# A change to a kernel

A Trainium2 kernel in raw Bass. Each change is traced through the code before it is run; then its result is given, and at the end why.

## The inputs

From the reference program:

~~~python
D_MODEL = 1024
BATCH = 1
SEQ = 1024
DEPTH = 1
D_CONV_A = D_MODEL
D_CONV_B = D_MODEL
K_SHORT = 3
K_CONF = 31
D_IN = 3 * D_CONV_A + 2 * D_CONV_B + 2 * D_MODEL
N_GROUPS = 4
EXPERTS_PER_GROUP = 8
N_EXPERTS = N_GROUPS * EXPERTS_PER_GROUP
TOP_K = 2
D_EXPERT = D_MODEL // 2
BLOCK_ROWS = 128
RMS_EPS = 1e-6
LN_EPS = 1e-5
kernel_name = "hybrid_shortconv_conformer_hmoe_block"
_drawn_inputs = setup_inputs
def setup_inputs(seed: int = 0) -> dict:
    key = jax.random.key(seed)
    ks = jax.random.split(key, 24)
    D, L = D_MODEL, DEPTH
    def nrm(k, shape, scale):
        return jax.random.normal(k, shape, jnp.float32) * scale
    return {
        "x": nrm(ks[0], (BATCH, SEQ, D), 1.0),
        "c": nrm(ks[1], (BATCH, D), 1.0),
        "w_ada": nrm(ks[2], (L, D, 6 * D), 0.5 * D ** -0.5),
        "b_ada": nrm(ks[3], (L, 6 * D), 0.02),
        "g_norm1": 1.0 + nrm(ks[4], (L, D), 0.05),
        "w_in": nrm(ks[5], (L, D, D_IN), D ** -0.5),
        "conv_a": nrm(ks[6], (L, K_SHORT, D_CONV_A), K_SHORT ** -0.5),
        "w_a_out": nrm(ks[7], (L, D_CONV_A, D), D_CONV_A ** -0.5),
        "conv_b": nrm(ks[8], (L, K_CONF, D_CONV_B), K_CONF ** -0.5),
        "b_conv_b": nrm(ks[9], (L, D_CONV_B), 0.02),
        "ln_conv_g": 1.0 + nrm(ks[10], (L, D_CONV_B), 0.05),
        "ln_conv_b": nrm(ks[11], (L, D_CONV_B), 0.02),
        "w_b_out": nrm(ks[12], (L, D_CONV_B, D), D_CONV_B ** -0.5),
        "w_o": nrm(ks[13], (L, D, D), D ** -0.5),
        "g_norm2": 1.0 + nrm(ks[14], (L, D), 0.05),
        "w_router_g": nrm(ks[15], (L, D, N_GROUPS), D ** -0.5),
        "b_router_g": nrm(ks[16], (L, N_GROUPS), 0.01),
        "w_router_e": nrm(ks[17], (L, D, N_EXPERTS), D ** -0.5),
        "b_router_e": nrm(ks[18], (L, N_EXPERTS), 0.01),
        "w_gate": nrm(ks[19], (L, N_EXPERTS, D, D_EXPERT), D ** -0.5),
        "w_up": nrm(ks[20], (L, N_EXPERTS, D, D_EXPERT), D ** -0.5),
        "w_down": nrm(ks[21], (L, N_EXPERTS, D_EXPERT, D), D_EXPERT ** -0.5),
        "g_final": 1.0 + nrm(ks[22], (D,), 0.05),
    }
def setup_inputs(seed=0):
    import zlib
    import numpy as np
    out = dict(_drawn_inputs(seed))
    spreads = {}
    factors = {'b_conv_b': 8.0,
     'ln_conv_g': 6.513,
     'ln_conv_b': 8.0,
     'g_norm2': 3.245,
     'b_router_g': 8.0,
     'b_router_e': 6.962}
    for name, (base, spread) in spreads.items():
        noise = np.random.default_rng([zlib.crc32(name.encode()), seed]).standard_normal(out[name].shape)
        drawn = base * np.exp(spread * noise) if base else spread * noise
        out[name] = __import__('jax').numpy.asarray(drawn.astype(out[name].dtype))
    for name, factor in factors.items():
        out[name] = (out[name] * factor).astype(out[name].dtype)
    return out
~~~

## The kernel

This version passes the check below. Parts that the changes do not touch are left out, as marked.

~~~python
from contextlib import ExitStack
import numpy as np
import concourse.bass as bass
from concourse import mybir
F32 = mybir.dt.float32
F32R = mybir.dt.float32r
I32 = mybir.dt.int32
ALU = mybir.AluOpType
ACT = mybir.ActivationFunctionType
AX_X = mybir.AxisListType.X
P = 128
RMS_EPS = 1e-6
# ... lines 13 to 21 left out
PS_SLOT = [0, 1, 2, 3, 0, 1, 2]
ROW_CONV_A, ROW_BIAS_B, ROW_LN_G, ROW_LN_B, ROW_G1, ROW_SH, ROW_SC, ROW_C = 31, 34, 35, 36, 37, 38, 39, 40
N_ROWS = 41
# ... lines 25 to 29 left out
CREDIT_DOWN = 2
def slab_turn(n):
    j = n - 8 * NK
    slot = j % 3
    before = [8 * NK - 4, 8 * NK - 1, 8 * NK - 2][j] if j < 3 else n - 3
    return slot, 8 * W_PER_ROUND[slot] + j // 3, before
def encoder_block(nc, x, c, w_ada, b_ada, g_norm1, w_in, conv_a, w_a_out, conv_b, b_conv_b, ln_g, ln_b,
                  w_b_out, w_o, g_norm2, w_rg, b_rg, w_re, b_re, w_gate, w_up, w_down, g_final, out):
    S, D = x.shape
    KT = D // P
    NT = S // P
    H = S // 2
    KB, KA = conv_b.shape[0], conv_a.shape[0]
    PAD_B, PAD_A = KB // 2, KA // 2
    NG = w_rg.shape[1]
    NE = w_re.shape[1]
    EPG = NE // NG
    F = w_gate.shape[2]
    FT = F // P
    PAIRS = 2 * S
    NBLK = PAIRS // P + NE
    NR = NG + NE
    assert D == S == 1024 and KT == 8 and NT == 8 and F == 512 and NBLK % 2 == 0
    with ExitStack() as ctx:
        base = (nc.sbuf_base + 63) // 64 * 64
        def at(name, offset, shape, dtype):
            return nc.alloc_sbuf_tensor_at(name, shape, dtype, offset=base + offset)
        T4 = 4 * D
        oA, oAl, oB, oBl = 0, 8 * T4, 16 * T4, 24 * T4
        oW = 32 * T4
        oS = oW + 9 * T4
        oR = oS + 4 * T4
        oM = oR + 4 * T4
# ... lines 63 to 84 left out
        rows = at("rows", oR, [P, 4, D], F32)
        GT1, SH2, A2, GT2 = range(4)
        top = [oM]
        def small(name, shape, dtype=F32):
# ... lines 89 to 96 left out
        ident = small("ident", [P, P])
        ones = small("ones", [P, P])
# ... lines 99 to 103 left out
        sig_c = small("sig_c", [P, KT])
        ss = small("ss", [P, NT])
        rstd = small("rstd", [P, NT])
        msq, root, newt = small("msq", [P, NT]), small("root", [P, NT]), small("newton", [P, NT])
        assert base + top[0] <= nc.sbuf_usable_end, (base + top[0], nc.sbuf_usable_end)
        junk3 = at("junk3", oW, [P, D], F32)
        h2 = at("h2", oW + T4, [P, 2, D], F32)
        w_r = at("w_r", oW + 3 * T4, [P, KT, NR], F32)
        b_r = at("b_r", oW + 3 * T4 + 2048, [P, NR], F32)
        logits = at("logits", oW + 3 * T4 + 4096, [P, NT, NR], F32)
        tri = at("tri", oW + 3 * T4 + 8192, [P, P], F32)
        onesr = ones
        ro = [oW + 3 * T4 + 8192 + 512]
        def rt(name, shape, dtype=F32):
# ... lines 118 to 124 stand in the diff
        thr = rt("thr", [P, NT])
        blk_no = rt("blk_no", [P, NBLK])
        gsm = rt("gsm", [P, 8, NT])
        oh_g = rt("oh_g", [P, NT, NG])
        tg = rt("tg", [P, NT, NG])
        te = rt("te", [P, NT, EPG])
        le = rt("le", [P, NT, EPG])
        oh_k = rt("oh_k", [P, 2, NT, EPG])
        big = rt("big", [P, NT, NE])
# ... lines 134 to 153 stand in the diff
        C8 = 2 * D
        e_raw = at("e_raw", 0, [P, NCH, C8], F32)
# ... lines 156 to 176 stand in the diff
        d_a = dram("d_short", [D, S])
        d_g = [dram("d_gate_a", [D, S]), dram("d_gate_b", [D, S])]
# ... lines 179 to 186 stand in the diff
        s_rows_in, s_g2_in, s_wr_in = sem("bias_rows_in"), sem("gfin_in"), sem("router_in")
        st_full = [sem(f"stream_full{i}") for i in range(4)]
        st_free = [sem(f"stream_free{i}") for i in range(4)]
# ... lines 190 to 205 left out
        s_ohi, s_olo = sem("wo_hi"), sem("wo_lo")
        pe_o, s_x1, s_ss3, s_r3, s_h2 = sem("pe_o"), sem("x1_ready"), sem("ssq3"), sem("rstd3"), sem("h2_ready")
        sp_x1, sp_h2, s_h2T, s_h2Tc, s_lg, s_lgev = (sem("x1_spilled"), sem("h2_spilled"), sem("h2T_ps"), sem("h2T_sb"),
# ... lines 209 to 215 stand in the diff
        s_xz, xg_full = sem("xg_zeroed"), [sem("xg_full0"), sem("xg_full1")]
        t_done, xThi, xTlo = sem("xT_done"), sem("xT_hi_done"), sem("xT_lo_done")
# ... lines 218 to 225 stand in the diff
        s_msq, s_root = sem("mean_square"), sem("root")
        s_lnv, s_lnr = sem("ln_var"), sem("ln_root")
        block = ctx.enter_context(nc.Block())
# ... lines 229 to 238 left out
        def load_tile(sp, m, src):
            if m >= 4:
                sp.wait_ge(st_free[m % 4], m // 4)
            sp.dma_start(tile(m), src).then_inc(st_full[m % 4], 16)
# ... lines 243 to 253 left out
        def _(sp):
            def held(s, value):
                sp.wait_ge(s, value)
                sp.sem_inc(sp_step, 1)
# ... lines 258 to 277 left out
            def load_slab(n):
                slot, _, before = slab_turn(n)
# ... lines 280 to 298 left out
            load_tile(sp, M_G2, g_norm2.partition_broadcast(P).rearrange("p a n -> p (a n)"))
            for k in range(KT):
                load_tile(sp, M_WO + k, w_o[k * P:(k + 1) * P, :])
            for i in range(NT):
                load_tile(sp, M_XR + i, x[i * P:(i + 1) * P, :])
                if i == 0:
                    sp.wait_ge(pe_slab, n0 + 2 * KT + CREDIT_SLAB)
                    sp.dma_start(w_r[:, :, 0:NG], w_rg.rearrange("(k p) n -> p k n", p=P)).then_inc(s_wr_in, 16)
# ... lines 307 to 346 stand in the diff
            g = nc.gpsimd
            steps = [0]
            def step(ins):
                steps[0] += 1
                ins.then_inc(s_fill, 1)
                pool.wait_ge(s_fill, steps[0])
            def held(s, value):
                pool.wait_ge(s, value)
                pool.sem_inc(p_step, 1)
            g.memset(ones[:], 1.0)
            g.memset(mean_w[:], 1.0 / D)
            step(g.memset(ident[:], 0.0))
            step(g.affine_select(out=ident[:], in_=ident[:], compare_op=ALU.not_equal, fill=1.0, base=0,
                                 pattern=[[-1, P]], channel_multiplier=1))
            g.memset(rows[:], 0.0).then_inc(s_const, 1)
            pool.wait_ge(s_const, 1)
            pool.wait_ge(s_cols, 2)
            with pool.Fori(0, KT) as ch:
                held(dve_evac, ch * 3 + (3 + CREDIT_DVE_EVAC))
                pool.dma_start(d_a[bass.ds(ch * P, P), :], conv_acc_a[:]).then_inc(sp_a, 16)
                for q in range(2):
                    held(act_evac, ch * 4 + (3 + q + CREDIT_ACT_EVAC))
                    pool.dma_start(d_g[q][bass.ds(ch * P, P), :], gate_st[:, q, :]).then_inc(sp_g[q], 16)
                for spilled, free in ((sp_a, a_free), (sp_g[0], g_free[0]), (sp_g[1], g_free[1])):
                    pool.wait_ge(spilled, ch * 16 + 16)
                    pool.sem_inc(free, 1)
            for j in range(KT):
# ... lines 374 to 376 left out
                pool.sem_inc(st_free[(M_GA + j) % 4], 1)
            pool.wait_ge(pe_slab, NK * KT + 2 * KT + CREDIT_SLAB)
            pool.wait_ge(w_lo_done, NK * KT + 2 * KT + CREDIT_SLAB)
            step(g.affine_select(out=tri[:], in_=ones[:], compare_op=ALU.is_gt, fill=0.0, base=0,
                                 pattern=[[1, P]], channel_multiplier=-1))
# ... lines 382 to 387 stand in the diff
            for i in range(NT):
                pool.wait_ge(s_x1, i + 1)
                pool.dma_start(d_x1[i * P:(i + 1) * P, :], tile(M_XR + i)).then_inc(sp_x1, 16)
                pool.wait_ge(s_h2, i + 1)
                pool.dma_start(d_h2[i * P:(i + 1) * P, :], h2[:, i % 2, :]).then_inc(sp_h2, 16)
                pool.wait_ge(sp_x1, 16 * (i + 1))
# ... lines 394 to 417 stand in the diff
            n_blk = pool.value_load(tab[0:1, NBLK:NBLK + 1], min_val=1, max_val=NBLK - 1)
            gather(0, 0, 1)
            gather(1, 1, 2)
            with pool.Fori(0, NBLK // 2) as pair:
                for s in range(2):
                    with pool.If(pair * 2 + s < n_blk):
# ... lines 424 to 434 stand in the diff
        @block.scalar
        def _(act):
# ... lines 437 to 441 left out
            a.activation(sig_c[:], cols[:, :, ROW_C], ACT.Sigmoid).then_inc(s_sigc, 1)
            for i in range(NT):
                wait_tile(act, M_X + i)
                a.activation(junk0[:], tile(M_X + i), ACT.Square, accum_out=ss[:, i:i + 1]).then_inc(s_ssq, 1)
                take_root(0, i)
                act.wait_ge(s_rstd, i + 1)
                a.activation(xn[:, i, :], tile(M_X + i), ACT.Copy, scale=rstd[:, i:i + 1]).then_inc(s_xn, 1)
                act.wait_ge(s_xn, i + 1)
                act.sem_inc(st_free[(M_X + i) % 4], 1)
            act.sem_inc(act_evac, CREDIT_ACT_EVAC)
# ... lines 452 to 517 left out
            for j in range(KT):
# ... lines 519 to 525 left out
                if j == 3:
                    act.wait_ge(s_bc, 4)
                    a.copy(rows[:, GT2, :], ps[:, 3, :]).then_inc(s_bcev, 1)
            for k in range(KT):
                wait_tile(act, M_WO + k)
                act.wait_ge(pe_slab, n0 + 2 * KT + CREDIT_SLAB)
                a.copy(B_hi[:, k, :], tile(M_WO + k)).then_inc(s_ohi, 1)
            def h2_copy(i):
# ... lines 534 to 536 left out
                a.copy(s2[:], ps[:, 2, :]).then_inc(s_h2Tc, 1)
            for i in range(NT):
                act.wait_ge(s_x1, i + 1)
                a.activation(junk3[:], tile(M_XR + i), ACT.Square, accum_out=ss[:, i:i + 1]).then_inc(s_ss3, 1)
# ... lines 541 to 543 left out
            h2_copy(NT - 1)
            act.wait_ge(s_e, 1)
# ... lines 546 to 567 stand in the diff
                        b = pair * 2 + s
                        for q in range(2):
                            act.wait_ge(e_full[4 + q], b * 16 + 16)
                            act.wait_ge(d_used, b * 2 + (q - 1 + CREDIT_DOWN))
                            a.copy(e_hi[:, 4 + q, :], e_raw[:, 4 + q, :]).then_inc(d_hi, 1)
                        act.wait_ge(gu0, b + 1)
                        a.activation(sg[:, 0, :], ps[:, 0, 0:F // 2], ACT.Sigmoid).then_inc(sgd, 1)
                        gu_split(0, b * 32 + 64, b * 4 + 1)
                        act.wait_ge(ht_ps, b * 2 + 1)
                        a.copy(hT_hi[:, 0:2, :], ps[:, 3, 0:2 * P]).then_inc(ht_hi, 1)
                        act.wait_ge(gu_used, b * 4 + 4)
                        a.activation(sg[:, 1, :], ps[:, 0, F:F + F // 2], ACT.Sigmoid).then_inc(sgd, 1)
                        gu_split(1, b * 32 + 64, b * 4 + 2)
                        act.wait_ge(ht_ps, b * 2 + 2)
                        a.copy(hT_hi[:, 2:4, :], ps[:, 3, 4 * P:6 * P]).then_inc(ht_hi, 1)
                        gu_split(2, b * 32 + 64, b * 4 + 3)
                        x_hi(1 - s, b + 3)
# ... lines 585 to 596 stand in the diff
            v = nc.vector
            steps = [0]
            def step(ins):
                steps[0] += 1
                ins.then_inc(dv, 1)
                dve.wait_ge(dv, steps[0])
            def held(s, value):
                dve.wait_ge(s, value)
                dve.sem_inc(dve_held, 1)
# ... lines 606 to 610 left out
            def rms(stage, i):
                n = stage * NT + i + 1
                m, r, t = msq[:, i:i + 1], rstd[:, i:i + 1], newt[:, i:i + 1]
                v.tensor_scalar(m, ss[:, i:i + 1], 1.0 / D, RMS_EPS, ALU.mult, ALU.add).then_inc(s_msq, 1)
# ... lines 615 to 802 left out
            for i in range(NT):
# ... lines 804 to 806 left out
                dve.sem_inc(ev2, 1)
                wait_tile(dve, M_XR + i)
                v.tensor_tensor(xt, s1[:], xt, ALU.add).then_inc(s_x1, 1)
# ... lines 810 to 813 left out
                if i >= 2:
                    dve.wait_ge(h2_free, i - 1)
                    dve.wait_ge(s_h2T, i - 1)
                hh = h2[:, i % 2, :]
                step(v.scalar_tensor_tensor(hh, xt, rstd[:, i:i + 1], rows[:, A2, :], ALU.mult, ALU.mult))
                v.tensor_tensor(hh, hh, rows[:, SH2, :], ALU.add).then_inc(s_h2, 1)
            logits_evac(NT - 2)
            logits_evac(NT - 1)
            dve.wait_ge(s_lgev, NT)
# ... lines 823 to 837 stand in the diff
            dve.sem_inc(s_e, 1)
            dve.wait_ge(s_exp, 1)
            step(v.tensor_reduce(row(1), tg[:], AX_X, ALU.add))
            step(v.reciprocal(row(1), row(1)))
            one_hot(oh_g[:], lg, row(0), iota_g[:], NG, tg[:])
            b4 = big[:].rearrange("p i (g e) -> p i g e", g=NG)
            step(v.tensor_tensor(b4, lexp.rearrange("p i (g e) -> p i g e", g=NG), bc(oh_g[:].unsqueeze(3), [P, NT, NG, EPG]), ALU.mult))
# ... lines 845 to 852 stand in the diff
            step(v.tensor_tensor(row(4), row(4), row(3), ALU.subtract))
# ... lines 854 to 861 stand in the diff
            dve.sem_inc(s_mask, 1)
            dve.wait_ge(s_exp, 2)
            step(v.tensor_scalar(row(6), row(5), 1.0, None, ALU.add))
            step(v.reciprocal(row(6), row(6)))
# ... lines 866 to 895 stand in the diff
                dve.wait_ge(gu_hi, value)
                v.tensor_tensor(e_lo[:, q, :], e_raw[:, q, :], e_hi[:, q, :].bitcast(F32), ALU.subtract).then_inc(gu_lo, 1)
            def x_lo(slot, value):
                dve.wait_ge(xThi, value)
                v.tensor_tensor(xT_lo[:, slot, :], ps[:, 1, :], xT_hi[:, slot, :].bitcast(F32), ALU.subtract).then_inc(xTlo, 1)
# ... lines 901 to 906 left out
            def h_lo(half, value):
                dve.wait_ge(ht_hi, value)
# ... lines 909 to 917 stand in the diff
                        b = pair * 2 + s
                        for q in range(2):
                            dve.wait_ge(d_hi, b * 2 + (q + 1))
                            v.tensor_tensor(e_lo[:, 4 + q, :], e_raw[:, 4 + q, :], e_hi[:, 4 + q, :].bitcast(F32),
                                            ALU.subtract).then_inc(d_lo, 1)
                        hidden(0, b * 2 + 1, b * 2 + 1, hd0)
                        h_lo(0, b * 2 + 1)
                        gu_split(0, b * 4 + 5)
                        hidden(1, b * 2 + 2, b * 2 + 2, hd1)
                        gu_split(1, b * 4 + 6)
                        h_lo(1, b * 2 + 2)
# ... lines 929 to 951 stand in the diff
            def three(dst, st_hi, st_lo, mv_hi, mv_lo, first, last):
                t.matmul(dst, st_hi, mv_hi, start=first, stop=False)
                t.matmul(dst, st_hi, mv_lo, start=False, stop=False)
                return t.matmul(dst, st_lo, mv_hi, start=False, stop=last)
            pe.wait_ge(s_fill, 2)
            pe.wait_ge(s_par, 16 * 8)
            for k in range(KT):
                last = t.transpose(ps[:, 2, k * N_ROWS:(k + 1) * N_ROWS], prow[0:N_ROWS, k * P:(k + 1) * P], ident[0:N_ROWS, 0:N_ROWS])
            last.then_inc(s_parT, 1)
            for i in range(NT):
# ... lines 962 to 964 left out
                for k in range(KT):
                    last = t.transpose(ps[:, i % 2, k * P:(k + 1) * P], xn[:, i, k * P:(k + 1) * P], ident[:])
                last.then_inc(s_xT, 1)
            pe.wait_ge(s_macc, 1)
            pe.wait_ge(s_const, 1)
            for q in range(2):
                for k in range(KT):
                    last = t.matmul(ps[:, 3, q * KT + k:q * KT + k + 1], macc1[:, q, k * P:(k + 1) * P], ones[:, 0:1], start=True, stop=True)
            last.then_inc(s_modc, 1)
            pe.sem_inc(pe_slab, CREDIT_SLAB)
            def slab_product(slot, dst, k_ready=None):
                for k in range(KT):
                    if k_ready is not None:
                        pe.wait_ge(k_ready, k + 1)
                    for h in range(2):
                        cols_h = slice(h * H, (h + 1) * H)
                        last = three(dst[:, cols_h], w_hi[:, slot, k * P:(k + 1) * P], w_lo[:, slot, k * P:(k + 1) * P],
# ... lines 982 to 1038 left out
            def h2_transpose(i):
# ... lines 1040 to 1044 left out
                for k in range(KT):
                    last = t.transpose(ps[:, 2, k * P:(k + 1) * P], h2[:, i % 2, k * P:(k + 1) * P], ident[:])
                last.then_inc(s_h2T, 1)
            def router(i):
# ... lines 1049 to 1054 left out
                for k in range(KT):
                    last = t.matmul(ps[:, 3, 0:NR], s2[:, k * P:(k + 1) * P], w_r[:, k, :], start=(k == 0), stop=(k == KT - 1))
                last.then_inc(s_lg, 1)
            pe.wait_ge(s_mlo, KT)
            for i in range(NT):
                pe.wait_ge(ev2, KT - 1 + i)
                for k in range(KT):
                    if i == 0:
                        pe.wait_ge(s_olo, k + 1)
                    for h in range(2):
                        ch_ = slice(h * H, (h + 1) * H)
                        last = three(ps[:, i % 2, ch_], A_hi[:, k, i * P:(i + 1) * P], A_lo[:, k, i * P:(i + 1) * P],
                                     B_hi[:, k, ch_], B_lo[:, k, ch_], k == 0, k == KT - 1)
                last.then_inc(pe_o, 1)
# ... lines 1069 to 1073 left out
            h2_transpose(NT - 1)
            router(NT - 1)
            pe.wait_ge(s_mask, 1)
# ... lines 1077 to 1083 stand in the diff
            def rows_transpose(slot):
                for k in range(KT):
                    last = t.transpose(ps[:, 1, k * P:(k + 1) * P], xg[:, slot, k * P:(k + 1) * P], ident[:])
                last.then_inc(t_done, 1)
            def hidden_transpose(half):
                for f in range(2):
                    last = t.transpose(ps[:, 3, half * 4 * P + f * P:half * 4 * P + (f + 1) * P], hid[:, half, f * P:(f + 1) * P], ident[:])
                last.then_inc(ht_ps, 1)
            def gate_up(half, slot, b):
                dst = ps[:, 0, half * F:(half + 1) * F].rearrange("p (w n) -> p w n", w=2)
                for q in range(4):
                    if half == 0:
                        pe.wait_ge(gu_lo, b * 4 + (q + 1))
                    for kk in range(2):
# ... lines 1098 to 1100 left out
                        last = three(dst, xT_hi[:, slot, k * P:(k + 1) * P], xT_lo[:, slot, k * P:(k + 1) * P],
# ... lines 1102 to 1145 left out
def kernel(**inputs):
# ... lines 1147 to 1160 left out
    S, D = arrays["in_x_dram"].shape
# ... lines 1162 to 1165 left out
~~~

## The check

Each version is built for the chip and then run in the instruction-level simulator with its race detector on. The run must end, and the outputs must be finite and agree with the reference within bounds. A version can fail by a data race, a semaphore race, a deadlock, NaN or inf, wrong values, a read of memory that it has not written, or a refusal by the build. The simulator fills memory that was never written with NaN and refuses most reads of bytes that still belong to an earlier tile.

## Change 1, to the kernel above

~~~diff
--- before.py
+++ after.py
@@ -118,7 +118,7 @@
             n = int(np.prod(shape[1:])) * 4
             t = at(name, ro[0], shape, dtype)
             ro[0] += (n + 31) // 32 * 32
-            assert ro[0] <= oS
+            assert ro[0] <= oS + T4
             return t
         iota_g = rt("iota_g", [P, NT, NG])
         iota_e = rt("iota_e", [P, NT, EPG])
@@ -134,20 +134,30 @@
         e_k = rt("e_k", [P, 2, NT, NE])
         mask = rt("mask", [P, NT, NE])
         cum = rt("cum", [P, NT + 1, NE])
-        nb_e = rt("nb_e", [P, NE])
-        pend = rt("pend", [P, 2, NE])
+        cnt_e = rt("cnt_e", [NE, 1])
+        cmp_nb = rt("cmp_nb", [NE, NT])
+        nb_e = rt("nb_e", [NE, 1])
+        nb_b = rt("nb_b", [NE, P])
+        tri_i = rt("tri_i", [P, P])
+        pend_e = rt("pend_e", [NE, 1])
+        cmp_b = rt("cmp_b", [NE, NBLK + 1])
         posf = rt("posf", [P, 2, NT])
-        cmp_nb = rt("cmp_nb", [P, NE, NT])
-        cmp_b = rt("cmp_b", [1, NBLK, NE])
+        blk_i = rt("blk_i", [P, 2, NT], I32)
+        blkf = rt("blkf", [P, 2, NT])
+        rowf = rt("rowf", [P, 2, NT])
+        tok1 = rt("tok1", [P, NT])
+        inv_b = rt("inv_b", [P, 2, NT, 2, NBLK])
+        oh_r = at("oh_r", oW, [P, 2, NT, P], F32)
+        iota_r = rt("iota_r", [P, P])
+        no_row = rt("no_row", [P, NBLK])
         tab = at("tab", oM, [1, 64], I32)
         posi = at("posi", oM + 256, [P, 2, NT], I32)
-        pair_id = at("pair_id", oM + 512, [P, NT, 2, 2], I32)
         w_tok = at("w_tok", oM + 768, [P, 2, NT], F32)
-        tabf = at("tabf", oM + 1024, [1, 64], F32)
-        idx_all = at("idx_all", oM + 1280, [P, NBLK + 2, 2], I32)
-        fill = at("fill", oM + 2048, [P, (NBLK + 2) * 2], I32)
+        idx_all = at("idx_all", oM + 1280, [P, NBLK + 2], I32)
+        w_all = at("w_all", oM + 1536, [P, NBLK], F32)
         g_idx = at("g_idx", oM + 2560, [P, 2], I32)
         s_idx = at("s_idx", oM + 2592, [P, 2], I32)
+        w_blk = at("w_blk", oM + 2624, [P, 2], F32)
         hT_hi = at("hT_hi", oM + 4224, [P, FT, P], F32R)
         hT_lo = at("hT_lo", oM + 4224 + 2048, [P, FT, P], F32R)
         NCH = 6
@@ -156,21 +166,16 @@
         e_hi = at("e_hi", NCH * 4 * C8, [P, NCH, C8], F32R)
         e_lo = at("e_lo", 2 * NCH * 4 * C8, [P, NCH, C8], F32R)
         oX = 3 * NCH * 4 * C8
-        xg = at("xg", oX, [P, 2, D], F32)
-        xT_hi = at("xT_hi", oX + 2 * T4, [P, 2, KT * P], F32R)
-        xT_lo = at("xT_lo", oX + 4 * T4, [P, 2, KT * P], F32R)
-        y_sb = at("y_sb", oX + 6 * T4, [P, 2, D], F32)
+        xT_hi = at("xT_hi", oX, [P, 2, KT * P], F32R)
+        xT_lo = at("xT_lo", oX + 2 * T4, [P, 2, KT * P], F32R)
+        y_sb = at("y_sb", oX + 4 * T4, [P, 2, D], F32)
+        xg = at("xg", oX + 6 * T4, [P, 2, D], F32)
         sg = at("sg", oX + 8 * T4, [P, 2, F // 2], F32)
         hid = at("hid", oX + 8 * T4 + 2048, [P, 2, F // 2], F32)
         assert oX + 8 * T4 + 4096 <= oR
-        NF = 3
-        f_y = [at("f_y0", 4 * 4 * C8, [P, 2, D], F32), at("f_y1", 5 * 4 * C8, [P, 2, D], F32),
-               at("f_y2", (NCH + 4) * 4 * C8, [P, 2, D], F32)]
-        f_x = at("f_x", (NCH + 5) * 4 * C8, [P, 2, D], F32)
-        f_x2 = at("f_x2", (2 * NCH + 4) * 4 * C8, [P, D], F32)
-        f_t = at("f_t", (2 * NCH + 4) * 4 * C8 + T4, [P, D], F32)
-        f_o = at("f_o", (2 * NCH + 5) * 4 * C8, [P, 2, D], F32)
-        f_xs = [f_x[:, 0, :], f_x[:, 1, :], f_x2[:]]
+        f_x = [at("f_x0", 4 * 4 * C8, [P, 4, D], F32), at("f_x1", (NCH + 4) * 4 * C8, [P, 4, D], F32)]
+        f_o = at("f_o", (2 * NCH + 4) * 4 * C8, [P, 4, D], F32)
+        f_junk = at("f_junk", oX, [P, D], F32)
         ps = ctx.enter_context(nc.psum_tensor("ps", [P, 4, S], F32))
         def dram(name, shape, dtype=F32):
             return nc.dram_tensor(name, shape, dtype, kind="Internal").ap()
@@ -179,8 +184,6 @@
         d_ma = dram("d_ma", [D, S])
         d_x1 = dram("d_x1", [S, D])
         d_h2 = dram("d_h2", [S, D])
-        d_y = dram("d_y", [PAIRS, D])
-        d_pos = dram("d_pos", [(NBLK + 2) * P, 2], I32)
         def sem(name):
             return ctx.enter_context(nc.semaphore(name))
         s_par, s_const, s_fill = sem("params_in"), sem("const_ready"), sem("const_steps")
@@ -209,7 +212,8 @@
                                                      sem("logits_ps"), sem("logits_sb"))
         s_exp, s_mask, s_rank, s_tab, s_pos = sem("exp_ready"), sem("mask_ready"), sem("rank_ps"), sem("tab_ready"), sem("pos_ready")
         s_e = sem("exp_in")
-        s_posd, s_tabin, s_dfill = sem("pos_stored"), sem("idx_in"), sem("pos_table_filled")
+        s_nb, s_start, s_pend, s_cmp, s_tabp = sem("blocks_ready"), sem("starts_ps"), sem("ends_ps"), sem("ends_cmp"), sem("tab_ps")
+        s_ohr, s_inv, s_w, s_yw = sem("one_hot_rows"), sem("inverse_ps"), sem("w_blk_ready"), sem("y_weighted")
         e_full = [sem(f"expert_full{i}") for i in range(NCH)]
         gu_hi, gu_lo, gu_used = sem("gu_hi"), sem("gu_lo"), sem("gu_used")
         d_hi, d_lo, d_used = sem("down_hi"), sem("down_lo"), sem("down_used")
@@ -218,8 +222,8 @@
         gu0, sgd, hd0, hd1, a_h = sem("gu0_done"), sem("sg_done"), sem("hid0_done"), sem("hid1_done"), sem("hid_half")
         ht_ps, ht_hi, ht_lo = sem("hT_ps"), sem("hT_hi_done"), sem("hT_lo_done")
         y_ev, y_st, h2_free, p_step, p_copy, moe_done = sem("y_evac"), sem("y_stored"), sem("h2_free"), sem("pool_step"), sem("pool_copy"), sem("moe_done")
-        f_full, f_free = [sem(f"f_full{i}") for i in range(NF)], sem("f_free")
-        f_s0, f_x2s, f_ssq, f_r, f_out, f_st = (sem("f_scaled"), sem("f_x2"), sem("f_ssq"), sem("f_rstd"), sem("f_out"), sem("f_stored"))
+        f_full = [sem(f"f_full{i}") for i in range(NT)]
+        f_ssq, f_out, f_st = sem("f_ssq"), sem("f_out"), sem("f_stored")
         a_free, g_free, y_free = sem("short_free"), [sem("gate_a_free"), sem("gate_b_free")], sem("y_free")
         dve_held, act_held, pe_held = sem("dve_held"), sem("act_held"), sem("pe_held")
         sp_step = sem("sync_step")
@@ -307,40 +311,42 @@
                     sp.dma_start(w_r[:, :, NG:NR], w_re.rearrange("(k p) n -> p k n", p=P)).then_inc(s_wr_in, 16)
                     sp.dma_start(b_r[:, 0:NG], b_rg.partition_broadcast(P).rearrange("p a n -> p (a n)")).then_inc(s_wr_in, 16)
                     sp.dma_start(b_r[:, NG:NR], b_re.partition_broadcast(P).rearrange("p a n -> p (a n)")).then_inc(s_wr_in, 16)
-            sp.wait_ge(s_tab, 1)
-            def load_gu(blk, q, e):
+            def load_gu(q, e):
                 for part, w in ((0, w_gate), (1, w_up)):
                     dst = e_raw[:, q, :].rearrange("p (k w n) -> p k w n", k=2, w=2)[:, :, part, :]
                     src = w[bass.ds(e, 1), 2 * q * P:2 * (q + 1) * P, :].rearrange("a (k p) n -> p (a k) n", p=P)
                     sp.dma_start(dst, src).then_inc(e_full[q], 16)
+            def load_down(q, e):
+                src = w_down[bass.ds(e, 1), 2 * q * P:2 * (q + 1) * P, :].rearrange("a (k p) n -> p (a k) n", p=P)
+                sp.dma_start(e_raw[:, 4 + q, :].rearrange("p (k n) -> p k n", k=2), src).then_inc(e_full[4 + q], 16)
+            sp.wait_ge(pe_o, NT)
+            for q in range(4):
+                load_gu(q, 0)
+            for q in range(2):
+                load_down(q, 0)
+            sp.wait_ge(s_tab, 1)
             n_blk = sp.value_load(tab[0:1, NBLK:NBLK + 1], min_val=1, max_val=NBLK - 1)
-            e0 = sp.value_load(tab[0:1, 0:1], min_val=0, max_val=NE - 1)
-            for q in range(4):
-                load_gu(0, q, e0)
             with sp.Fori(0, NBLK) as b:
                 with sp.If(b < n_blk):
-                    e = sp.value_load(tab[0:1, bass.ds(b, 1)], min_val=0, max_val=NE - 1)
-                    for q in range(2):
-                        held(d_lo, b * 2 + (q - 1 + CREDIT_DOWN))
-                        src = w_down[bass.ds(e, 1), 2 * q * P:2 * (q + 1) * P, :].rearrange("a (k p) n -> p (a k) n", p=P)
-                        sp.dma_start(e_raw[:, 4 + q, :].rearrange("p (k n) -> p k n", k=2), src).then_inc(e_full[4 + q], 16)
-                    e_next = sp.value_load(tab[0:1, bass.ds(b + 1, 1)], min_val=0, max_val=NE - 1)
-                    for q in range(4):
-                        held(gu_lo, b * 4 + (q + 1))
-                        load_gu(b + 1, q, e_next)
+                    with sp.If(b + 1 < n_blk):
+                        e_next = sp.value_load(tab[0:1, bass.ds(b + 1, 1)], min_val=0, max_val=NE - 1)
+                        for q in range(4):
+                            held(gu_lo, b * 4 + (q + 1))
+                            load_gu(q, e_next)
+                        for q in range(2):
+                            held(d_lo, b * 2 + (q + 1 + CREDIT_DOWN))
+                            load_down(q, e_next)
+                    with sp.If(n_blk < b + 2):
+                        for q in range(4):
+                            sp.sem_inc(e_full[q], 32)
             sp.wait_ge(moe_done, 1)
-            sp.dma_start(rows[:, SH2, :], g_final.partition_broadcast(P).rearrange("p a n -> p (a n)")).then_inc(s_g2_in, 16)
-            for i in range(NT):
-                if i >= NF:
-                    sp.wait_ge(f_free, i - NF + 1)
-                y_rows = d_y[2 * i * P:2 * (i + 1) * P, :].rearrange("(p k) n -> p k n", k=2)
-                sp.dma_start(f_y[i % NF][:], y_rows).then_inc(f_full[i % NF], 16)
-                sp.dma_start(f_xs[i % NF], d_x1[i * P:(i + 1) * P, :]).then_inc(f_full[i % NF], 16)
-                if i >= 1:
-                    sp.wait_ge(f_out, i)
-                    sp.dma_start(out[(i - 1) * P:i * P, :], f_o[:, (i - 1) % 2, :]).then_inc(f_st, 16)
-            sp.wait_ge(f_out, NT)
-            sp.dma_start(out[(NT - 1) * P:NT * P, :], f_o[:, (NT - 1) % 2, :]).then_inc(f_st, 16)
+            for i in range(NT):
+                sp.dma_start(f_x[i // 4][:, i % 4, :], d_x1[i * P:(i + 1) * P, :]).then_inc(f_full[i], 16)
+                if i == 0:
+                    sp.dma_start(rows[:, SH2, :], g_final.partition_broadcast(P).rearrange("p a n -> p (a n)")).then_inc(s_g2_in, 16)
+            for i in range(NT):
+                sp.wait_ge(f_out, i + 1)
+                sp.dma_start(out[i * P:(i + 1) * P, :], f_o[:, i % 4, :]).then_inc(f_st, 16)
             sp.wait_ge(f_st, 16 * NT)
         @block.gpsimd
         def _(pool):
@@ -382,6 +388,10 @@
             g.iota(iota_g[:], pattern=[[0, NT], [1, NG]], base=0, channel_multiplier=0, allow_small_or_imprecise_dtypes=True)
             g.iota(iota_e[:], pattern=[[0, NT], [1, EPG]], base=0, channel_multiplier=0, allow_small_or_imprecise_dtypes=True)
             g.iota(thr[:], pattern=[[P, NT]], base=0, channel_multiplier=0, allow_small_or_imprecise_dtypes=True)
+            step(g.affine_select(out=tri_i[:], in_=ones[:], compare_op=ALU.is_ge, fill=0.0, base=0,
+                                 pattern=[[1, P]], channel_multiplier=-1))
+            g.iota(iota_r[:], pattern=[[1, P]], base=0, channel_multiplier=0, allow_small_or_imprecise_dtypes=True)
+            g.iota(tok1[:], pattern=[[P, NT]], base=1, channel_multiplier=1, allow_small_or_imprecise_dtypes=True)
             g.iota(blk_no[:], pattern=[[1, NBLK]], base=0, channel_multiplier=0, allow_small_or_imprecise_dtypes=True)
             step(g.memset(cum[:, 0, :], 0.0))
             pool.sem_inc(s_const, 1)
@@ -394,24 +404,11 @@
                 pool.sem_inc(st_free[(M_XR + i) % 4], 1)
                 pool.wait_ge(sp_h2, 16 * (i + 1))
                 pool.sem_inc(h2_free, 1)
-            for k in range(2):
-                g.iota(pair_id[:, :, k, 0:1], pattern=[[P, NT]], base=0, channel_multiplier=1)
-                g.iota(pair_id[:, :, k, 1:2], pattern=[[2 * P, NT]], base=k, channel_multiplier=2)
-            step(g.memset(fill[:], 4 * PAIRS))
-            pool.dma_start(d_pos.rearrange("(p b) t -> p (b t)", p=P), fill[:]).then_inc(s_dfill, 16)
+            step(g.memset(xg[:], 0.0))
+            step(g.memset(idx_all[:, NBLK:], 2 * PAIRS))
             pool.wait_ge(s_pos, 1)
-            step(g.memset(xg[:], 0.0))
-            pool.wait_ge(s_dfill, 16)
-            for k in range(2):
-                for i in range(NT):
-                    g.indirect_dma_start(d_pos, bass.IndirectOffsetOnAxis(ap=posi[:, k, i:i + 1], axis=0),
-                                         pair_id[:, i, k, :], None, bounds_check=NBLK * P - 1,
-                                         oob_is_err=False).then_inc(s_posd, 16)
-            pool.wait_ge(s_posd, 16 * PAIRS // P)
-            pool.dma_start(idx_all[:], d_pos.rearrange("(b p) t -> p b t", p=P)).then_inc(s_tabin, 16)
-            pool.wait_ge(s_tabin, 16)
             def gather(slot, blk, copies):
-                g.tensor_copy(g_idx[:, slot:slot + 1], idx_all[:, bass.ds(blk, 1), 0:1].rearrange("p a t -> p (a t)")).then_inc(p_copy, 1)
+                g.tensor_copy(g_idx[:, slot:slot + 1], idx_all[:, bass.ds(blk, 1)]).then_inc(p_copy, 1)
                 held(p_copy, copies)
                 g.indirect_dma_start(xg[:, slot, :], None, d_h2, bass.IndirectOffsetOnAxis(ap=g_idx[:, slot:slot + 1], axis=0),
                                      bounds_check=S - 1, oob_is_err=False).then_inc(xg_full[slot], 16)
@@ -424,11 +421,14 @@
                         b = pair * 2 + s
                         held(t_done, b + 2)
                         gather(s, b + 2, b * 2 + 3)
-                        g.tensor_copy(s_idx[:, s:s + 1], idx_all[:, bass.ds(b, 1), 1:2].rearrange("p a t -> p (a t)")).then_inc(p_copy, 1)
+                        g.tensor_copy(s_idx[:, s:s + 1], idx_all[:, bass.ds(b, 1)]).then_inc(p_copy, 1)
                         held(p_copy, b * 2 + 4)
-                        held(y_ev, b + 2)
-                        g.indirect_dma_start(d_y, bass.IndirectOffsetOnAxis(ap=s_idx[:, s:s + 1], axis=0), y_sb[:, s, :], None,
-                                             bounds_check=PAIRS - 1, oob_is_err=False).then_inc(y_st, 16)
+                        g.tensor_copy(w_blk[:, s:s + 1], w_all[:, bass.ds(b, 1)]).then_inc(s_w, 1)
+                        pool.wait_ge(y_ev, b + 2)
+                        g.tensor_tensor(y_sb[:, s, :], y_sb[:, s, :], rows[:, GT2, :], ALU.mult).then_inc(s_yw, 1)
+                        held(s_yw, b + 1)
+                        g.indirect_dma_start(d_x1, bass.IndirectOffsetOnAxis(ap=s_idx[:, s:s + 1], axis=0), y_sb[:, s, :], None,
+                                             bounds_check=S - 1, oob_is_err=False, compute_op=ALU.add).then_inc(y_st, 16)
                         pool.wait_ge(y_st, b * 16 + 16)
                         pool.sem_inc(y_free, 1)
             pool.sem_inc(moe_done, 1)
@@ -546,22 +546,21 @@
             a.activation(tg[:], tg[:], ACT.Exp).then_inc(s_exp, 1)
             act.wait_ge(s_e, 2)
             a.activation(gsm[:, 5, :], gsm[:, 4, :], ACT.Exp).then_inc(s_exp, 1)
-            a.activation(sig_c[0:1, 0:1], ones[0:1, 0:1], ACT.Sigmoid)
             act.sem_inc(y_ev, 1)
             act.sem_inc(y_free, CREDIT_STORE)
-            act.wait_ge(s_tab, 1)
             def gu_split(q, full, before):
                 act.wait_ge(e_full[q], full)
                 if before is not None:
                     act.wait_ge(gu_used, before)
                 a.copy(e_hi[:, q, :], e_raw[:, q, :]).then_inc(gu_hi, 1)
+            for q in range(4):
+                gu_split(q, 32, None)
+            act.wait_ge(s_tab, 1)
             def x_hi(slot, value):
                 act.wait_ge(t_done, value)
                 a.copy(xT_hi[:, slot, :], ps[:, 1, :]).then_inc(xThi, 1)
             n_blk = act.value_load(tab[0:1, NBLK:NBLK + 1], min_val=1, max_val=NBLK - 1)
             x_hi(0, 2)
-            for q in range(4):
-                gu_split(q, 32, None)
             with act.Fori(0, NBLK // 2) as pair:
                 for s in range(2):
                     with act.If(pair * 2 + s < n_blk):
@@ -585,12 +584,11 @@
                         gu_split(3, b * 32 + 64, b * 4 + 4)
                         act.wait_ge(d_used, b * 2 + (2 + CREDIT_DOWN))
                         act.wait_ge(y_free, b + (CREDIT_STORE - 1))
-                        a.copy(y_sb[:, s, :], ps[:, 2, :]).then_inc(y_ev, 1)
-            for i in range(NT):
-                act.wait_ge(f_full[i % NF], 32 * (i // NF + 1))
-                a.activation(f_y[i % NF][:, 0, :], f_y[i % NF][:, 0, :], ACT.Copy, scale=w_tok[:, 0, i:i + 1]).then_inc(f_s0, 1)
-                act.wait_ge(f_x2s, i + 1)
-                a.activation(f_y[i % NF][:, 0, :], f_t[:], ACT.Square, accum_out=ss[:, i:i + 1]).then_inc(f_ssq, 1)
+                        act.wait_ge(s_w, b + 1)
+                        a.activation(y_sb[:, s, :], ps[:, 2, :], ACT.Copy, scale=w_blk[:, s:s + 1]).then_inc(y_ev, 1)
+            for i in range(NT):
+                act.wait_ge(f_full[i], 16)
+                a.activation(f_junk[:], f_x[i // 4][:, i % 4, :], ACT.Square, accum_out=ss[:, i:i + 1]).then_inc(f_ssq, 1)
                 take_root(2, i)
         @block.vector
         def _(dve):
@@ -823,15 +821,15 @@
             dve.wait_ge(s_const, 2)
             def bc(ap, shape):
                 return ap.to_broadcast(shape)
+            FAR = 1.0e3
             def row(r):
                 return gsm[:, r, :]
             def one_hot(dst, values, best, iota, width, tmp):
                 shape = [P, NT, width]
                 step(v.tensor_tensor(tmp, values, bc(best.unsqueeze(2), shape), ALU.is_equal))
-                step(v.scalar_tensor_tensor(tmp, tmp, -1.0e3, iota, ALU.mult, ALU.add))
+                step(v.scalar_tensor_tensor(tmp, tmp, -FAR, iota, ALU.mult, ALU.add))
                 step(v.tensor_reduce(row(2), tmp, AX_X, ALU.min))
-                step(v.tensor_scalar(row(2), row(2), 1.0e3, None, ALU.add))
-                step(v.tensor_tensor(dst, iota, bc(row(2).unsqueeze(2), shape), ALU.is_equal))
+                step(v.tensor_tensor(dst, tmp, bc(row(2).unsqueeze(2), shape), ALU.is_equal))
             lg, lexp = logits[:, :, 0:NG], logits[:, :, NG:NR]
             step(v.tensor_reduce(row(0), lg, AX_X, ALU.max))
             step(v.tensor_tensor(tg[:], lg, bc(row(0).unsqueeze(2), [P, NT, NG]), ALU.subtract))
@@ -845,8 +843,6 @@
             step(v.tensor_reduce(le[:], big[:].rearrange("p i (g e) -> p i e g", g=NG), AX_X, ALU.add))
             step(v.tensor_reduce(row(3), le[:], AX_X, ALU.max))
             one_hot(oh_k[:, 0], le[:], row(3), iota_e[:], EPG, te[:])
-            step(v.tensor_scalar(te[:], oh_k[:, 0], -1.0, 1.0, ALU.mult, ALU.add))
-            step(v.tensor_tensor(le[:], le[:], te[:], ALU.mult))
             step(v.scalar_tensor_tensor(le[:], oh_k[:, 0], NEG, le[:], ALU.mult, ALU.add))
             step(v.tensor_reduce(row(4), le[:], AX_X, ALU.max))
             one_hot(oh_k[:, 1], le[:], row(4), iota_e[:], EPG, te[:])
@@ -854,8 +850,7 @@
             dve.sem_inc(s_e, 1)
             for k in range(2):
                 e4 = e_k[:, k].rearrange("p i (g e) -> p i g e", g=NG)
-                step(v.tensor_copy(e4, bc(oh_g[:].unsqueeze(3), [P, NT, NG, EPG])))
-                step(v.tensor_tensor(e4, e4, bc(oh_k[:, k].unsqueeze(2), [P, NT, NG, EPG]), ALU.mult))
+                step(v.tensor_tensor(e4, bc(oh_g[:].unsqueeze(3), [P, NT, NG, EPG]), bc(oh_k[:, k].unsqueeze(2), [P, NT, NG, EPG]), ALU.mult))
             step(v.tensor_tensor(mask[:], e_k[:, 0], e_k[:, 1], ALU.add))
             for i in range(NT):
                 step(v.tensor_tensor(cum[:, i + 1, :], cum[:, i, :], mask[:, i, :], ALU.add))
@@ -866,30 +861,43 @@
             step(v.tensor_tensor(w_tok[:, 0, :], row(6), row(1), ALU.mult))
             step(v.tensor_tensor(w_tok[:, 1, :], w_tok[:, 0, :], row(5), ALU.mult))
             dve.wait_ge(s_rank, 1)
-            cnt = ps[:, 0, H:H + NE]
-            step(v.tensor_copy(nb_e[:], cnt))
-            step(v.tensor_tensor(cmp_nb[:], bc(nb_e[:].unsqueeze(2), [P, NE, NT]), bc(thr[:].unsqueeze(1), [P, NE, NT]), ALU.is_gt))
+            step(v.tensor_tensor(cnt_e[:], ps[0:NE, 1, 0:1], ident[0:NE, 0:1], ALU.max))
+            step(v.tensor_scalar(cmp_nb[:], thr[0:NE, :], cnt_e[:, 0:1], None, ALU.is_lt))
             step(v.tensor_reduce(nb_e[:], cmp_nb[:], AX_X, ALU.add))
-            step(v.tensor_copy(pend[:, 0, :], nb_e[:]))
-            cur, shift = 0, 1
-            while shift < NE:
-                step(v.tensor_copy(pend[:, 1 - cur, 0:shift], pend[:, cur, 0:shift]))
-                step(v.tensor_tensor(pend[:, 1 - cur, shift:], pend[:, cur, shift:], pend[:, cur, 0:NE - shift], ALU.add))
-                cur, shift = 1 - cur, 2 * shift
-            step(v.tensor_tensor(cmp_b[:], bc(pend[0:1, cur, :].unsqueeze(1), [1, NBLK, NE]),
-                                 bc(blk_no[0:1].unsqueeze(2), [1, NBLK, NE]), ALU.is_le))
-            step(v.memset(tabf[:], 0.0))
-            step(v.tensor_reduce(tabf[:, 0:NBLK], cmp_b[:], AX_X, ALU.add))
-            step(v.tensor_scalar(tabf[:, 0:NBLK], tabf[:, 0:NBLK], float(NE - 1), None, ALU.min))
-            step(v.tensor_copy(tabf[:, NBLK:NBLK + 1], pend[0:1, cur, NE - 1:NE]))
-            v.tensor_copy(tab[:], tabf[:]).then_inc(s_tab, 1)
-            step(v.tensor_tensor(nb_e[:], pend[:, cur, :], nb_e[:], ALU.subtract))
-            step(v.scalar_tensor_tensor(mask[:], bc(nb_e[:].unsqueeze(1), [P, NT, NE]), float(P),
+            step(v.tensor_scalar(nb_b[:], ones[0:NE, :], nb_e[:, 0:1], None, ALU.mult))
+            dve.sem_inc(s_nb, 1)
+            dve.wait_ge(s_start, 1)
+            step(v.tensor_copy(cum[:, 0, :], ps[:, 3, 0:NE]))
+            step(v.scalar_tensor_tensor(mask[:], bc(cum[:, 0, :].unsqueeze(1), [P, NT, NE]), float(P),
                                         ps[:, 0, 0:NT * NE].rearrange("p (i e) -> p i e", i=NT), ALU.mult, ALU.add))
             for k in range(2):
                 step(v.tensor_tensor(e_k[:, k], e_k[:, k], mask[:], ALU.mult))
                 step(v.tensor_reduce(posf[:, k, :], e_k[:, k], AX_X, ALU.add))
-            v.tensor_copy(posi[:], posf[:]).then_inc(s_pos, 1)
+            step(v.tensor_copy(posi[:], posf[:]))
+            dve.wait_ge(h2_free, NT)
+            step(v.tensor_scalar(blk_i[:], posi[:], P.bit_length() - 1, None, ALU.arith_shift_right))
+            step(v.tensor_copy(blkf[:], blk_i[:]))
+            step(v.scalar_tensor_tensor(rowf[:], blkf[:], -float(P), posf[:], ALU.mult, ALU.add))
+            for k in range(2):
+                step(v.tensor_tensor(inv_b[:, k, :, 1, :], bc(blk_no[:].unsqueeze(1), [P, NT, NBLK]),
+                                     bc(blkf[:, k, :].unsqueeze(2), [P, NT, NBLK]), ALU.is_equal))
+                step(v.tensor_tensor(inv_b[:, k, :, 0, :], inv_b[:, k, :, 1, :], bc(tok1[:].unsqueeze(2), [P, NT, NBLK]), ALU.mult))
+                step(v.tensor_tensor(inv_b[:, k, :, 1, :], inv_b[:, k, :, 1, :], bc(w_tok[:, k, :].unsqueeze(2), [P, NT, NBLK]), ALU.mult))
+                v.tensor_tensor(oh_r[:, k], bc(iota_r[:].unsqueeze(1), [P, NT, P]), bc(rowf[:, k, :].unsqueeze(2), [P, NT, P]),
+                                ALU.is_equal).then_inc(s_ohr, 1)
+                if k == 0:
+                    dve.wait_ge(s_pend, 1)
+                    step(v.tensor_copy(pend_e[:], ps[0:NE, 3, H:H + 1]))
+                    step(v.tensor_scalar(cmp_b[:, 0:NBLK], blk_no[0:NE, :], pend_e[:, 0:1], None, ALU.is_ge))
+                    step(v.tensor_copy(cmp_b[:, NBLK:NBLK + 1], nb_e[:]))
+                    dve.sem_inc(s_cmp, 1)
+            dve.wait_ge(s_tabp, 1)
+            step(v.tensor_copy(tab[:, NBLK:NBLK + 1], ps[0:1, 1, H + NBLK:H + NBLK + 1]))
+            v.tensor_scalar(tab[:, 0:NBLK], ps[0:1, 1, H:H + NBLK], float(NE - 1), None, ALU.min).then_inc(s_tab, 1)
+            dve.wait_ge(s_inv, 1)
+            step(v.tensor_scalar(no_row[:], ps[:, 2, 0:NBLK], 0.0, 2.0 * PAIRS, ALU.is_equal, ALU.mult))
+            step(v.scalar_tensor_tensor(idx_all[:, 0:NBLK], ps[:, 2, 0:NBLK], -1.0, no_row[:], ALU.add, ALU.add))
+            v.tensor_copy(w_all[:], ps[:, 2, NBLK:2 * NBLK]).then_inc(s_pos, 1)
             for s, n in ((d_lo, CREDIT_DOWN), (ht_lo, CREDIT_DOWN), (hd0, 1), (hd1, 1)):
                 dve.sem_inc(s, n)
             def gu_split(q, value):
@@ -909,9 +917,9 @@
                 v.tensor_tensor(hT_lo[:, 2 * half:2 * half + 2, :], ps[:, 3, half * 4 * P:half * 4 * P + 2 * P],
                                 hT_hi[:, 2 * half:2 * half + 2, :].bitcast(F32), ALU.subtract).then_inc(ht_lo, 1)
             n_blk = dve.value_load(tab[0:1, NBLK:NBLK + 1], min_val=1, max_val=NBLK - 1)
-            x_lo(0, 1)
             for q in range(4):
                 gu_split(q, q + 1)
+            x_lo(0, 1)
             with dve.Fori(0, NBLK // 2) as pair:
                 for s in range(2):
                     with dve.If(pair * 2 + s < n_blk):
@@ -929,23 +937,14 @@
                         x_lo(1 - s, b + 2)
                         gu_split(2, b * 4 + 7)
                         gu_split(3, b * 4 + 8)
-            base_steps = steps[0]
-            for i in range(NT):
-                y, xr = f_y[i % NF], f_xs[i % NF]
-                dve.wait_ge(f_full[i % NF], 32 * (i // NF + 1))
-                dve.wait_ge(f_s0, i + 1)
-                step(v.scalar_tensor_tensor(y[:, 1, :], y[:, 1, :], w_tok[:, 1, i:i + 1], y[:, 0, :], ALU.mult, ALU.add))
-                step(v.tensor_tensor(y[:, 1, :], y[:, 1, :], rows[:, GT2, :], ALU.mult))
-                v.tensor_tensor(f_t[:], y[:, 1, :], xr, ALU.add).then_inc(f_x2s, 1)
-                dve.wait_ge(f_x2s, i + 1)
+            for i in range(NT):
                 dve.wait_ge(f_ssq, i + 1)
-                dve.sem_inc(f_free, 1)
                 step(rms(2, i))
                 dve.wait_ge(s_g2_in, 16)
-                if i >= 2:
-                    dve.wait_ge(f_st, 16 * (i - 1))
-                v.scalar_tensor_tensor(f_o[:, i % 2, :], f_t[:], rstd[:, i:i + 1], rows[:, SH2, :], ALU.mult, ALU.mult).then_inc(f_out, 1)
-                dve.wait_ge(f_out, i + 1)
+                if i >= 4:
+                    dve.wait_ge(f_st, 16 * (i - 3))
+                v.scalar_tensor_tensor(f_o[:, i % 4, :], f_x[i // 4][:, i % 4, :], rstd[:, i:i + 1], rows[:, SH2, :],
+                                       ALU.mult, ALU.mult).then_inc(f_out, 1)
         @block.tensor
         def _(pe):
             t = nc.tensor
@@ -1077,7 +1076,20 @@
             pe.wait_ge(ev2, KT + NT)
             t.matmul(ps[:, 0, 0:NT * NE], tri[:], mask[:].rearrange("p i e -> p (i e)"), start=True, stop=False)
             t.matmul(ps[:, 0, 0:NT * NE], ones[:], cum[:, 0:NT, :].rearrange("p i e -> p (i e)"), start=False, stop=True)
-            t.matmul(ps[:, 0, H:H + NE], ones[:], cum[:, NT, :], start=True, stop=True).then_inc(s_rank, 1)
+            t.matmul(ps[0:NE, 1, 0:1], cum[:, NT, :], ones[:, 0:1], start=True, stop=True).then_inc(s_rank, 1)
+            pe.wait_ge(s_nb, 1)
+            t.matmul(ps[:, 3, 0:NE], nb_b[:], tri[0:NE, 0:NE], start=True, stop=True).then_inc(s_start, 1)
+            t.matmul(ps[0:NE, 3, H:H + 1], tri_i[0:NE, 0:NE], nb_e[:], start=True, stop=True).then_inc(s_pend, 1)
+            def inverse(k):
+                pe.wait_ge(s_ohr, k + 1)
+                for i in range(NT):
+                    last = t.matmul(ps[:, 2, 0:2 * NBLK], oh_r[:, k, i, :], inv_b[:, k, i].rearrange("p c b -> p (c b)"),
+                                    start=(k == 0 and i == 0), stop=(k == 1 and i == NT - 1))
+                return last
+            inverse(0)
+            pe.wait_ge(s_cmp, 1)
+            t.matmul(ps[0:1, 1, H:H + NBLK + 1], ones[0:NE, 0:1], cmp_b[:], start=True, stop=True).then_inc(s_tabp, 1)
+            inverse(1).then_inc(s_inv, 1)
             for s, n in ((t_done, 1), (d_used, CREDIT_DOWN)):
                 pe.sem_inc(s, n)
             pe.wait_ge(s_pos, 1)
~~~

### Trace

1. Hunks in order.
- `rt` limit: `oS` becomes `oS + T4`.
- Routing tiles: `cnt_e`, `nb_b`, `tri_i`, `inv_b`, `iota_r`, `no_row` and others are new. `oh_r` is at oW; `idx_all` is narrower; `w_all` and `w_blk` are new in oM.
- `xT_hi`, `xT_lo`, `y_sb`, `xg` move; the `f_*` buffers are rebuilt.
- `d_y` and `d_pos` go.
- Semaphores: `s_nb`, `s_start`, `s_pend`, `s_cmp`, `s_tabp`, `s_ohr`, `s_inv`, `s_w`, `s_yw` and eight `f_full`.
- SP: expert 0 is preloaded after `pe_o`; the prefetch becomes conditional, with `sem_inc(e_full[q], 32)` on the last block; a new tail.
- Pool: more constants, earlier `xg` memset, no position table, a GT2 multiply, and an accumulating scatter into `d_x1`.
- ACT: earlier gate/up split, scaled `y_sb` evacuation, shorter tail.
- DVE: shorter `one_hot`, per-expert counts, inverse tables, shorter tail.
- PE: small matmuls into `ps` indices 1, 2 and 3.

2. Space. T4 = 4096 and NBLK = 48. `rt` starts at oW+20992. Tiles through `cum` total 7392 bytes. Then come 32+32+32+512+512+32+224 (through `cmp_b`, 8768), four arrays of 64 plus `posf` less one, that is 64×4 = 256 (9024), `tok1` 32, `inv_b` 6144, `iota_r` 512 and `no_row` 192, which makes 15904. The end is oW+36896 = oS+32, under the new limit oS+T4. `no_row` is written only after `s_inv`, at the end of routing. The assertion holds.

3. Phase overlaps, in units of T4. `e_raw` is 0–12, `e_hi` 12–24, `e_lo` 24–36, `xT_hi` 36–38, `xT_lo` 38–40, `y_sb` 40–42, `xg` 42–44. `oh_r` is 32–34, which is `junk3` and `h2[:,0]` earlier and `e_lo[:,4]` later. DVE has `dve.wait_ge(h2_free, NT)` before writing it, and logits have been evacuated, so the transposes are done. DVE writes `e_lo[:,4]` only after `s_inv`, so PE has read `oh_r`. This closes.
The tenants of oS and the homes of `s1` and `s2` are in lines left out. So the early `xg` memset and the early writes of `tri_i`, `tok1` and `iota_r` cannot be settled on the page.

4. Early preload. `sp.wait_ge(pe_o, NT)` follows the last o-product, the last reader of A and B. `last.then_inc(pe_o, 1)` sits on a matmul, and the Trainium skill's TensorE page states that MATMULs complete in program order. `e_raw` and the ACT write to `e_hi` (after `e_full[q] >= 32`) come after that. Closed.
Is block 0 always expert 0? `ALU.max` with `ident[0:NE, 0:1]` raises only partition 0 to at least 1, so `nb_e[0] >= 1` and tab[0] = 0. The largest block count is 16+31 = 47 = NBLK-1. Closed.

5. Routing arithmetic. `cnt_e` is [32,1] from `cum[:, NT, :]` transposed times ones. `thr < cnt` counts ceil(cnt/128). `tri` (f > p) gives exclusive starts, and `tri_i` (f >= p) inclusive ends. `ps[:,3,0:NE]` and `ps[0:NE,3,H]` are different banks, so DVE reading the first does not meet PE writing the second. `cum[:,0,:]` is overwritten after `s_start`, and PE's earlier reads of it precede that in order. `one_hot` compares `tmp` with its minimum; iota-1000 is exact and unique. Each instruction has one PSUM tensor input. Empty rows become 0-1+4096 = 4095, beyond S-1, and are skipped.

6. Inverse matmuls. One accumulation group goes into `ps[:,2,0:96]`, `start` only at k=0, i=0. The tab matmul between the two halves goes to `ps[0:1,1,H:...]`, a different bank, so it does not clear the group's bits. `s_ohr` reaches 1 and then 2. Both `inv_b` halves are stepped before `s_ohr`. Closed.

7. Accumulating scatter. A block holds one expert and a token picks two different experts, so indices are unique within one DMA. `pool.wait_ge(y_st, b * 16 + 16)` separates successive accumulates, which is what the Trainium skill's DMA page asks for. `sp_x1` was awaited, and `moe_done` precedes the reload. The Pool multiply is SBUF only. ACT waits for `s_w`, and Pool rewrites `w_blk[s]` two blocks later, after waiting on `y_ev`. Closed.

8. Down prefetch. For block b, `held(d_lo, b*2 + (q+1+2))` means 2 credits plus 2b+q+1 subtractions, so `e_raw[:,4+q]` is consumed before the overwrite. ACT waits `b*16+16`; the preload gives 16. Closed.

9. Gate/up counts, with n = n_blk. The preload gives `e_full[q]` = 32. Trips b = 0 to n-2 each add two DMA increments of 16, reaching 32n. Trip n-1 adds 32 by `sp.sem_inc(e_full[q], 32)`. ACT in block b waits for `b * 32 + 64`. At b = 0 this is 64, at b = n-2 it is 32n, and at b = n-1 it is 32n+32. The totals agree, so no wait on `e_full[q]` asks for more than is added.

10. Are the last increments ordered with the wait at 32n? On trip n-2 SP holds on `gu_lo`, issues `load_gu(q, e_next)` for four q, holds on `d_lo`, and issues two down loads. On trip n-1 the first `If` is false and the second runs `sp.sem_inc(e_full[q], 32)` at once. No line between `load_gu` of trip n-2 and that increment waits for `e_full[q]`, or for anything ACT does after consuming it. The `d_lo` hold is met by the first instructions of DVE's block n-2, before ACT's `gu_split` of that block.

11. With n = 20, after trip 17 `e_full[0]` becomes 608. Trip 18 issues two DMAs that would bring it to 640. Trip 19 adds 32 immediately. ACT in block 18 waits for 18*32+64 = 640. That value can be met by 608+32 from SP with neither DMA landed, or by the DMAs. The DMA page says a semaphore count shared by in-flight sources does not show which bytes landed. ACT may then run `a.copy(e_hi[:, q, :], e_raw[:, q, :])` on chunks still being written. Could the earlier waits close it? `gu_lo` concerns the old contents only, and `d_lo` concerns chunks 4 and 5. It does not close. Since PAIRS/P = 16 blocks are the least, n >= 16 and this pair of trips always occurs.

12. Tail. `f_x0`, `f_x1` and `f_o` lie in e chunks 4–5 and are loaded after `moe_done`. `f_o` slot reuse waits `16*(i-3)` stores, though successive stores share `f_st`; that is a smaller doubt of the same kind. `f_junk` lies over `xT_hi`, dead by then.

13. Ranking. The unseen homes of `s1`, `s2` and oS leave a possible data race. The unordered `e_full` increment is visible on every schedule: a wait that different increments can meet. The forecast is a semaphore race.

Verdict before the run: it fails with a semaphore race (chance of passing: 14 in 100).

### Result

The version failed with a semaphore race.

~~~text
SemaphoreRace: SP (I-560) increments semaphore 190:expert_full0 from 1056 to 1088 and is not ordered after Activation (I-5229)'s wait for it >= 1056, which can be met by SP (I-510) (incremented it to 1040), SP (I-511) (incremented it to 1056) and also by this update: on hardware the wait may pass after either.
~~~

## Trying a fix

Steps 10 and 11 found this. With n = 33, Activation waits for 1056 in block 31; SP's two loads reach 1040 and 1056, while its unordered dummy adds 32 towards 1088. The dummy must follow `gu_lo`; step 12's shared `f_st` needs store ordering too.

~~~diff
--- before.py
+++ after.py
@@ -339,4 +339,5 @@
                     with sp.If(n_blk < b + 2):
                         for q in range(4):
+                            held(gu_lo, b * 4 + (q + 1))
                             sp.sem_inc(e_full[q], 32)
             sp.wait_ge(moe_done, 1)
@@ -347,4 +348,6 @@
             for i in range(NT):
                 sp.wait_ge(f_out, i + 1)
+                if i >= 1:
+                    sp.wait_ge(f_st, 16 * i)
                 sp.dma_start(out[i * P:(i + 1) * P, :], f_o[:, i % 4, :]).then_inc(f_st, 16)
             sp.wait_ge(f_st, 16 * NT)
~~~

On trip n-1 the hold asks for at most 4n subtractions, all made by block n-2 after Activation's wait at 32n. The dummy is therefore ordered after it, and only block n-1 needs the dummy, so no cycle arises. Stores now complete one by one, and DVE's `f_st` waits need only earlier stores. The main remaining risk is a hidden data race in the reused space, such as the early `xg` memset or `f_junk`. Chance of passing: 76 in 100.

The patched version passed the check.

The patched version passed; it was not run on a chip. The `gu_lo` hold cures the reported fault and keeps the early preload and the conditional prefetch. The added `f_st` wait serialises the output stores, so their overlap is given up. One semaphore per `f_o` slot would order that reuse and keep the overlap. No run tested the `f_st` hunk alone, so its need for the check is not proven.

## Why change 1 failed

An increment that a wait did not count is safe if it is ordered after that wait, or after the increments that the wait counted. The message shows that the dummy was ordered after neither.

In the earlier kernel, each increment of `e_full[0]` to `e_full[3]` inside the loop came from a load behind `held(gu_lo, b * 4 + (q + 1))`. That hold followed the subtraction, the `gu_hi` copy and so Activation's wait.

A chip could be harmed (not run): Activation may copy `e_raw` before the weights land. The Trainium skill's DMA page says that only the full DMA count means that the data landed, and here the dummy can stand in for it.

The trace in hindsight. The forecast before the first run reached the real cause. Steps 9 to 11 decided it, and their formulas hold for n = 33 as well as for the example n = 20. Step 10's "before ACT's `gu_split` of that block" rests partly on left-out PE lines for chunk 0; the verdict does not need it.

Step 3's unseen tenants of oS are not settled by the failure; the patched version's pass shows no objection there.

Step 12's doubt about `f_st` is sound on a chip: at i = 4 the wait needs 16, which a mixture of four stores in flight can supply. The earlier kernel passed with `dve.wait_ge(f_st, 16 * (i - 1))`, but there each tile's loads stood between the stores, while here all loads come before the first store, so that pass does not show that the checker would accept this wait.

To carry over. When a conditional prefetch replaces its last loads with a bare `sem_inc`, check that the increment is still ordered after the consumer's preceding wait, as the loads were, or after the increments which that wait counts. Equal totals show only that the increments add up to what the waits on that semaphore ask for.
